# A change to a kernel

A Trainium2 kernel in Tile. Each change is traced through the code before it is run; then its result is given, and at the end why.

## The inputs

From the reference program:

~~~python
D_MODEL = 1024
BATCH = 1
SEQ = 512
DEPTH = 1
DEC_BATCH = 1
DEC_SEQ = 512
PAST_LEN = 128
PLE_DIM = 256
M_HEADS = 4
M_QK = 128
M_V = 256
M_CHUNK = 64
M_CONV = 5
A_HEADS = 8
A_NOPE = 128
A_ROPE = 64
A_V = 128
Q_LORA = 256
KV_LORA = 256
ROPE_THETA = 10000.0
Q_BLOCK = 128
D_FF = -(-(8 * D_MODEL) // (3 * 256)) * 256
EPS = 1e-6
M_QK_W = 2 * M_HEADS * M_QK
M_V_W = M_HEADS * M_V
M_GATE_W = 4 * M_HEADS
MERGE_W = 2 * D_MODEL
IN_SIZES = (M_QK_W, M_V_W, M_V_W, M_GATE_W, Q_LORA, KV_LORA, A_ROPE, MERGE_W)
IN_W = M_QK_W + 2 * M_V_W + M_GATE_W + Q_LORA + KV_LORA + A_ROPE + MERGE_W
kernel_name = "hybrid_mlstm_mla_encoder"
_drawn_inputs = setup_inputs
def setup_inputs(seed: int = 0) -> dict:
    key = jax.random.key(seed)
    ks = jax.random.split(key, 32)
    def nrm(k, shape, scale):
        return jax.random.normal(k, shape, jnp.float32) * scale
    def gain(k, shape):
        return 1.0 + 0.05 * jax.random.normal(k, shape, jnp.float32)
    i_bias = nrm(ks[10], (DEPTH, 2 * M_HEADS), 0.1)
    f_bias = 3.0 + nrm(ks[11], (DEPTH, 2 * M_HEADS), 0.5)
    return {
        "x_prompt": nrm(ks[0], (BATCH, SEQ, D_MODEL), 1.0),
        "x_sample": nrm(ks[1], (DEC_BATCH, DEC_SEQ, D_MODEL), 1.0),
        "p_prompt": nrm(ks[2], (DEPTH, BATCH, SEQ, PLE_DIM), 1.0),
        "p_sample": nrm(ks[3], (DEPTH, DEC_BATCH, DEC_SEQ, PLE_DIM), 1.0),
        "g_mix": gain(ks[4], (DEPTH, D_MODEL)),
        "w_in": nrm(ks[5], (DEPTH, D_MODEL, IN_W), D_MODEL ** -0.5),
        "b_gate": jnp.concatenate([i_bias, f_bias], axis=-1),
        "conv_w": nrm(ks[6], (DEPTH, M_CONV, M_QK_W), M_CONV ** -0.5),
        "g_mhead": gain(ks[7], (DEPTH, M_V_W)),
        "w_mo": nrm(ks[8], (DEPTH, M_V_W, D_MODEL), M_V_W ** -0.5),
        "g_q": gain(ks[9], (DEPTH, Q_LORA)),
        "w_uq": nrm(ks[12], (DEPTH, Q_LORA, A_HEADS * (A_NOPE + A_ROPE)), Q_LORA ** -0.5),
        "g_kv": gain(ks[13], (DEPTH, KV_LORA)),
        "w_ukv": nrm(ks[14], (DEPTH, KV_LORA, A_HEADS * (A_NOPE + A_V)), KV_LORA ** -0.5),
        "w_ao": nrm(ks[15], (DEPTH, A_HEADS * A_V, D_MODEL), (A_HEADS * A_V) ** -0.5),
        "w_out": nrm(ks[16], (DEPTH, D_MODEL, D_MODEL), D_MODEL ** -0.5),
        "g_ffn": gain(ks[17], (DEPTH, D_MODEL)),
        "w_gate": nrm(ks[18], (DEPTH, D_MODEL, D_FF), D_MODEL ** -0.5),
        "w_up": nrm(ks[19], (DEPTH, D_MODEL, D_FF), D_MODEL ** -0.5),
        "w_down": nrm(ks[20], (DEPTH, D_FF, D_MODEL), D_FF ** -0.5),
        "w_ple": nrm(ks[21], (DEPTH, PLE_DIM, D_MODEL), PLE_DIM ** -0.5),
        "w_ple_gate": nrm(ks[22], (DEPTH, D_MODEL, D_MODEL), D_MODEL ** -0.5),
        "g_final": gain(ks[23], (D_MODEL,)),
    }
def setup_inputs(seed=0):
    import zlib
    import numpy as np
    out = dict(_drawn_inputs(seed))
    spreads = {}
    factors = {'g_mhead': 17.293, 'g_q': 8.0, 'g_kv': 8.0, 'g_ffn': 6.006}
    for name, (base, spread) in spreads.items():
        noise = np.random.default_rng([zlib.crc32(name.encode()), seed]).standard_normal(out[name].shape)
        drawn = base * np.exp(spread * noise) if base else spread * noise
        out[name] = __import__('jax').numpy.asarray(drawn.astype(out[name].dtype))
    for name, factor in factors.items():
        out[name] = (out[name] * factor).astype(out[name].dtype)
    return out
~~~

## The kernel

This version passes the check below. Parts that the changes do not touch are left out, as marked.

~~~python
from contextlib import ExitStack
import concourse.bass as bass
import concourse.tile as tile
from concourse import mybir
from concourse._compat import with_exitstack
F32 = mybir.dt.float32
F32R = mybir.dt.float32r
I32 = mybir.dt.int32
AF = mybir.ActivationFunctionType
ALU = mybir.AluOpType
PSUM = bass.MemoryType.PSUM
DRAM = bass.MemoryType.DRAM
P = 128
T = 512
NB = T // P
G = 2
D = 1024
KD = D // P
# ... lines 19 to 26 left out
COLS = dict(
# ... lines 28 to 37 left out
for _i in range(2):
    W8[f"cq{_i}"] = 25 + _i
# ... lines 40 to 54 left out
def encoder_kernel(ctx: ExitStack, tc: tile.TileContext, a):
# ... lines 56 to 69 left out
    V, S, E, GP = (Engine(e) for e in (nc.vector, nc.scalar, nc.tensor, nc.gpsimd))
    cp = ctx.enter_context(tc.tile_pool(name="const", bufs=1))
    sm = ctx.enter_context(tc.tile_pool(name="sm", bufs=1))
    dr = ctx.enter_context(tc.tile_pool(name="dr", bufs=1, space=DRAM))
    ids = [0]
    def nm(s):
        ids[0] += 1
        return f"{s}_{ids[0]}"
    class Slots:
        def __init__(self, name, side=None, **bufs):
            self.ctx = ExitStack()
            self.pool = self.ctx.enter_context(tc.tile_pool(name=name, bufs=1, side=side, reuse_waits="tile"))
            self.bufs = bufs
        def __call__(self, tag, n, dt=F32, shape=(P, T)):
            return self.pool.tile(list(shape), dt, name=nm(n), tag=tag, bufs=self.bufs[tag])
        def close(self):
            self.ctx.close()
    WP = Slots("WP", wst=2, whi=2, wlo=2)
    EV = Slots("EV", ch=2, bk=2)
    class Banks:
        def __init__(self, name, bufs, tags):
            self.ctx = ExitStack()
            self.pool = self.ctx.enter_context(tc.tile_pool(name=name, bufs=1, space=PSUM, reuse_waits="tile"))
            self.bufs = bufs
            self.tags = {n: t for t, ns in tags.items() for n in ns.split()}
        def __call__(self, n):
            t = self.tags[n]
            return self.pool.tile([P, T], F32, name=nm(n), tag=t, bufs=self.bufs[t])
    pb = [None]
    def banks(name, bufs, **tags):
        if pb[0]:
            pb[0].ctx.close()
        pb[0] = Banks(name, bufs, tags) if name else None
    def bank(n="mm"):
        return pb[0](n)
    banks("P1", dict(mm=3, sc=2, tp=2, bc=1), mm="mm", sc="sT nm", tp="ssc tpc vtp ht", bc="rbc")
# ... lines 106 to 117 left out
    S.activation(out=first, in_=one, func=AF.Copy, scale=one)
    rcol = [cp.tile([P, 2 * NB], F32, name=f"rcol{g}") for g in range(G)]
    hg = cp.tile([P, 8], F32, name="hg")
    V.tensor_scalar(out=hg, in0=cols[:, 24:32], scalar1=0.5, scalar2=None, op0=ALU.mult)
# ... lines 122 to 140 left out
        whi, wlo = w
        bk = bank(bn)[:, tok]
# ... lines 143 to 153 left out
    def rsqrt(src, n, scale):
        w = 8 if n <= 8 else 32
        def tl(k, dt=F32, bufs=2):
            return sm.tile([P, w], dt, name=nm(k), tag=f"{k}{w}", bufs=1 if w != 8 or k in ("ri", "ru", "rv") else bufs)[:, :n]
        v = tl("rv") if w == 8 else src
        V.tensor_scalar(out=v, in0=src, scalar1=scale, scalar2=EPS, op0=ALU.mult, op1=ALU.add)
        sh = tl("ri", I32)
        V.tensor_scalar(out=sh, in0=v.bitcast(I32), scalar1=1, scalar2=None, op0=ALU.logical_shift_right)
        y0 = tl("ry", I32) if w == 8 else sh
        V.tensor_scalar(out=y0, in0=sh, scalar1=-1, scalar2=MAGIC, op0=ALU.mult, op1=ALU.add)
        y = y0.bitcast(F32)
        t = tl("rt")
        V.tensor_tensor(out=t, in0=y, in1=y, op=ALU.mult)
        V.tensor_tensor(out=t, in0=t, in1=v, op=ALU.mult)
        t2 = tl("ru")
        V.scalar_tensor_tensor(out=t2, in0=t, scalar=-10.0 / 3, in1=t, op0=ALU.add, op1=ALU.mult)
        y1 = tl("rx") if w == 8 else y
        V.scalar_tensor_tensor(out=y1, in0=t2, scalar=5.0, in1=y, op0=ALU.add, op1=ALU.mult)
        t = tl("rt")
        V.tensor_tensor(out=t, in0=y1, in1=y1, op=ALU.mult)
        V.scalar_tensor_tensor(out=t, in0=t, scalar=-27.0 / 1024, in1=v, op0=ALU.mult, op1=ALU.mult)
        y2 = tl("rw") if w == 8 else t2
        V.scalar_tensor_tensor(out=y2, in0=t, scalar=0.5625, in1=y1, op0=ALU.add, op1=ALU.mult)
        return y2
    def sumsq(pc, sqs, b0=0, nb=NB):
        for i in range(nb):
            for k, q in enumerate(sqs):
                E.matmul(
                    pc[:, 2 * i : 2 * i + 2], q[:, (b0 + i) * P : (b0 + i + 1) * P], ones[:, 0:2],
                    start=k == 0, stop=k == len(sqs) - 1,
                )
    def spread(r, diag, b0=0, nb=NB):
        rh = sm.tile([P, 8], F32R, name=nm("rh"), tag="rh", bufs=2)[:, 0 : 2 * nb]
        V.tensor_copy(out=rh, in_=r)
        rl = sm.tile([P, 8], F32, name=nm("rl"), tag="rl", bufs=2)[:, 0 : 2 * nb]
        V.tensor_tensor(out=rl, in0=r, in1=rh.bitcast(F32), op=ALU.subtract)
        bc = bank("rbc")[:, b0 * P : (b0 + nb) * P]
# ... lines 191 to 200 left out
    def spread_f32(r, b0=0, nb=NB, bn="rbc"):
        bc = bank(bn)
        for i in range(nb):
            E.matmul(
                bc[:, (b0 + i) * P : (b0 + i + 1) * P], r[:, 2 * i : 2 * i + 1].to_broadcast([P, P]), ident,
                start=True, stop=True,
            )
        return bc[:, b0 * P : (b0 + nb) * P]
    def rstd_bank(sqs, n, sl, keep=None, b0=0, nb=NB):
        pc = bank("ssc")
        sumsq(pc, sqs, b0, nb)
# ... lines 212 to 214 left out
        return spread(r, lambda: sl("tr", "diag", F32R), b0, nb)
    class SumSq:
        def __init__(self, sl, tag):
            self.sl, self.tag, self.sq = sl, tag, []
        def add(self, src, keep=False, tok=slice(0, T)):
            q = self.sl(self.tag, "sq")
            S.activation(out=q[:, tok], in_=src[:, tok], func=AF.Square)
            if self.sq and not keep:
                V.tensor_tensor(out=self.sq[0][:, tok], in0=self.sq[0][:, tok], in1=q[:, tok], op=ALU.add)
            else:
                self.sq.append(q)
        def rstd_bank(self, n, b0=0, nb=NB):
            return rstd_bank(self.sq, n, self.sl, None, b0, nb)
    def gsplit(src, gcol, sl, tag, n):
        hi = sl(tag, n + "h", F32R)
        S.activation(out=hi, in_=src, func=AF.Copy, scale=gcol)
        lo = sl(tag, n + "l", F32R)
        V.scalar_tensor_tensor(out=lo, in0=src, scalar=gcol, in1=hi.bitcast(F32), op0=ALU.mult, op1=ALU.subtract)
# ... lines 233 to 235 left out
    MC = Slots("MC", b1=2)
# ... lines 237 to 249 left out
    def raw(bk, sl=LAT):
# ... lines 251 to 256 left out
    wst, wq = (WP("wst", "wst", F32, (P, 1024)) for _ in range(2))
# ... lines 258 to 322 left out
    def hproj(w, g, out, bk=None):
        V.tensor_tensor(out=out, in0=rs1[g], in1=proj1(w, h[g]) if bk is None else bk, op=ALU.mult)
# ... lines 325 to 330 left out
        V.tensor_tensor(out=s, in0=early["gate", g], in1=rs1[g], op=ALU.mult)
        S.activation(out=s, in_=s, func=AF.Identity, bias=col("b_gate"))
# ... lines 333 to 358 left out
    V.scalar_tensor_tensor(out=u, in0=lf, scalar=-1.0, in1=lf, op0=ALU.mult, op1=ALU.min)
    S.activation(out=u, in_=u, func=AF.Exp)
    V.tensor_scalar(out=z, in0=u, scalar1=2.0, scalar2=None, op0=ALU.add)
    V.reciprocal(out=z, in_=z)
    V.tensor_tensor(out=z, in0=u, in1=z, op=ALU.mult)
    V.tensor_tensor(out=u, in0=z, in1=z, op=ALU.mult)
    V.tensor_scalar(out=q, in0=u, scalar1=1.0 / 17, scalar2=None, op0=ALU.mult)
    for n in (15, 13, 11, 9, 7, 5, 3):
        V.scalar_tensor_tensor(out=q, in0=q, scalar=1.0 / n, in1=u, op0=ALU.add, op1=ALU.mult)
    V.scalar_tensor_tensor(out=q, in0=q, scalar=1.0, in1=z, op0=ALU.add, op1=ALU.mult)
    V.tensor_scalar(out=lf, in0=lf, scalar1=0.0, scalar2=None, op0=ALU.min)
    V.scalar_tensor_tensor(out=lf, in0=q, scalar=-2.0, in1=lf, op0=ALU.mult, op1=ALU.add)
# ... lines 371 to 378 left out
        V.tensor_copy(out=dst[0:32], in_=src[0:32])
        V.tensor_copy(out=dst[32:64], in_=src[32:64, ::-1])
# ... lines 381 to 388 left out
    V.tensor_tensor_scan(out=b, data0=rmask, data1=rf, initial=0.0, op0=ALU.mult, op1=ALU.add)
    A = [row(f"A{d}") for d in range(NB)]
    V.tensor_tensor(out=A[0], in0=ri, in1=b, op=ALU.subtract)
    M = row("M")
    mprev = sm.tile([64, 4], F32, name="mprev")
# ... lines 394 to 414 left out
    V.tensor_tensor(out=em, in0=b, in1=M, op=ALU.add)
    S.activation(out=em, in_=em, func=AF.Exp, scale=-1.0)
    V.tensor_scalar(out=M, in0=M, scalar1=-1.0, scalar2=None, op0=ALU.mult)
# ... lines 418 to 435 left out
    def mlstm_proj(hd):
        qk = [[None, None] for _ in range(G)]
        for qi, nme in enumerate(["q", "k"]):
            w = w8(f"{nme}{hd}")
            ch = 4 * qi + hd
            for g in range(G):
# ... lines 442 to 444 left out
                S.activation(out=acc, in_=bk, func=AF.Copy, scale=cw[2])
# ... lines 446 to 451 left out
                S.activation(out=bk, in_=acc, func=AF.Tanh, scale=0.5)
# ... lines 453 to 456 left out
        for g in range(G):
# ... lines 458 to 471 left out
            for i in range(NB):
# ... lines 473 to 475 left out
                S.activation(out=hi_, in_=src, func=AF.Copy, scale=sc)
# ... lines 477 to 481 left out
        for g in range(G):
            (qh, ql), (kh, kl) = qk[g]
            st = []
            for j in range(NB):
# ... lines 486 to 491 left out
                S.activation(out=s, in_=bk, func=AF.Copy, scale=0.25 * P**-0.5)
# ... lines 493 to 495 left out
        for c in range(2):
            w = w8(f"o{2 * hd + c}")
            for g in range(G):
                to[g][c] = hproj(w, g, M1("to", "to"))
                S.activation(out=to[g][c], in_=to[g][c], func=AF.Tanh, scale=0.5)
                hc = hg[:, 2 * hd + c : 2 * hd + c + 1]
                S.activation(out=to[g][c], in_=to[g][c], func=AF.Identity, scale=hc, bias=hc)
        mst[hd] = (sts, va, to)
    def mlstm_chain(hd, g):
# ... lines 505 to 507 left out
        ssq = sm.tile([P, NB], F32, name=nm("ssm"), tag="ssm", bufs=2)
        dn = sm.tile([P, 2 * NB], F32, name=nm("dn"), tag="dn", bufs=2)
        rc = sm.tile([P, 2 * NB], F32, name=nm("rc"), tag="rc", bufs=2)
        for d in range(2):
            rw = 32 * d + 4 * g + hd
            b0 = EV("bk", "b0")
            nc.sync.dma_start(b0, nmd[rw : rw + 1].to_broadcast([P, T]))
            b1 = MC("b1", "b1")
            GP.tensor_tensor(
                out=b1.rearrange("p (a b) -> p a b", a=NB), in0=b0.rearrange("p (a b) -> p a b", a=NB),
# ... lines 518 to 523 left out
            for j in range(NB):
                blocks = range(j, NB) if d == 0 else range(0, j + 1)
                for n, i in enumerate(blocks):
                    src = b1 if i == j else b0
# ... lines 528 to 538 left out
            for i in range(NB):
                js = list(range(0, i + 1)) if d == 0 else list(range(i, NB))
                bk = bank("nm")[:, 0:258]
# ... lines 542 to 556 left out
                V.reciprocal(out=rc[:, e : e + 1], in_=dn[:, e : e + 1])
                if d == 0:
                    S.activation(out=hm[:, i, :], in_=bk[:, 0:256], func=AF.Copy, scale=rc[:, e : e + 1])
                else:
                    V.scalar_tensor_tensor(
                        out=hm[:, i, :], in0=bk[:, 0:256], scalar=rc[:, e : e + 1], in1=hm[:, i, :],
# ... lines 563 to 575 left out
    def lat_norms():
        pairs = [(n, gn, g) for n, gn in (("ckv", "g_kv"), ("cq", "g_q")) for g in range(G)]
# ... lines 578 to 584 left out
        ro = sm.tile([P, 32], F32, name="ro")
# ... lines 586 to 590 left out
        for j, (n, gn, g) in enumerate(pairs):
            c = slice(8 * j, 8 * j + 8)
            V.scalar_tensor_tensor(
                out=r[:, c], in0=r[:, c], scalar=SCALE if n == "cq" else 1.0, in1=rcol[g], op0=ALU.mult, op1=ALU.mult
# ... lines 595 to 609 left out
    def merge_gate(name, dst, c):
        w = w8(f"{name}{c}")
        for g in range(G):
            t = hproj(w, g, EV("bk", "tg"))
            S.activation(out=t, in_=t, func=AF.Tanh, scale=0.5)
# ... lines 615 to 621 left out
    banks("P2", dict(pj=2, sc=3, tp=2, av=1), pj="mm pj", sc="sc", tp="pt", av="av")
# ... lines 623 to 625 left out
    for n in ("cq", "ckv"):
# ... lines 627 to 649 left out
    nc.sync.dma_start(cos, a["cos"])
    sin = Q.pool.tile([P, T], F32, name="sin")
    nc.sync.dma_start(sin, a["sin"])
    def rope_steps(t, s):
        for i in range(2):
            f, o = slice(64 * i, 64 * i + 64), slice(64 - 64 * i, 128 - 64 * i)
            yield V.tensor_tensor(out=s[o], in0=t[f], in1=sin[f], op=ALU.mult)
        yield V.tensor_tensor(out=t, in0=t, in1=cos, op=ALU.mult)
        yield V.tensor_tensor(out=t, in0=t, in1=s, op=ALU.add)
    kst = []
    for g in range(G):
        gs = AX("rt", "gs")
        for i in range(4):
            nc.sync.dma_start(gs[32 * i : 32 * i + 32], gsd[g][32 * (i // 2) : 32 * (i // 2) + 32])
        for _ in rope_steps(gs, AX("rt", "rs")):
            pass
        kh = Q.pool.tile([P, T], F32R, name=f"kh{g}")
        kl = Q.pool.tile([P, T], F32R, name=f"kl{g}")
        S.copy(kh, gs)
        lo_of(kl, gs, kh)
        kst.append((kh, kl))
    halves_ = [(hd, g) for hd in range(AH) for g in range(G)]
    NU = len(halves_)
    was, wload, qn, kn, vn, vts, rots, rsteps, qst, att = ({} for _ in range(10))
    def wa_load(hd):
        wload[hd] = WP("wst", "wst", F32, (P, 1024))
        nc.sync.dma_start(wload[hd][:, 0:768], a["wa"][hd])
    QK, RO = slice(256, 768), slice(0, 256)
    def wa_hi(hd, c):
        if hd not in was:
            was[hd] = [WP(n, n, F32R, (P, 1024)) for n in ("whi", "wlo")]
        S.copy(was[hd][0][:, c], wload[hd][:, c])
    def wa_lo(hd, c):
        hi, lo = was[hd]
        lo_of(lo[:, c], wload[hd][:, c], hi[:, c])
    def wa_split(hd, c):
        wa_hi(hd, c)
        wa_lo(hd, c)
    def rot_proj(m, g):
        t, w = AX("rt", "rp"), AX("rt", "rs")
        S.copy(t, proj1(was[max(2 * m - 1, 0)], lat["cq"][g], 2, 0, "pj"))
        rots[m, g] = (t, w)
        rsteps[m, g] = rope_steps(t, w)
    def rot(m, g, n):
        for _ in range(n):
            next(rsteps[m, g])
    def rot_hi(m, g):
        t, w = rots[m, g]
        S.copy(w.bitcast(F32R), t)
    def rot_lo(m, g):
        t, w = rots[m, g]
        V.tensor_tensor(out=t.bitcast(F32R), in0=t, in1=w, op=ALU.subtract)
    def rot_put(m, g):
        t, w = rots[m, g]
        qst[m, g] = [Q("qst", "qs", F32R) for _ in range(2)]
        for i, st in enumerate(qst[m, g]):
            for b in range(4):
                f = 32 * i + 64 * (b // 2)
                nc.sync.dma_start(st.bitcast(F32)[32 * b : 32 * b + 32], (w, t)[b % 2][f : f + 32])
    def proj_hi(to, u, n, off):
        hd, g = halves_[u]
        bk = proj1(was[hd], lat[n][g], 2, off, "pj")
        hi = Q("qkv", "qh", F32R)
        S.copy(hi, bk)
        to[u] = (hi, Q("qkv", "ql", F32R), bk)
    def proj_lo(to, u):
        hi, lo, bk = to[u]
        lo_of(lo, bk, hi)
    def v_load(u):
        hd, g = halves_[u]
        vt = vts[u] = Q("vt", "avt")
        c = hd % 4 * P
        nc.sync.dma_start(vt.rearrange("p (a b) -> p a b", a=NB), vd[g][hd // 4].rearrange("a p c -> p a c")[:, :, c : c + P])
    def v_split(u):
        vn[u] = [Q("qkv", n, F32R) for n in ("vh", "vl")]
        S.copy(vn[u][0], vts[u])
        lo_of(vn[u][1], vts[u], vn[u][0], V if u == NU - 1 else GP)
    def score(u, i):
        hd, g = halves_[u]
        if i == 0:
            att[u] = dict(
                mx=sm.tile([P, NB], F32, name=nm("mx"), tag="mx", bufs=2),
                den=sm.tile([P, NB], F32, name=nm("den"), tag="den", bufs=2),
                rc=sm.tile([P, NB], F32, name=nm("rc4"), tag="rc4", bufs=1),
                bk={}, p={}, tp={},
            )
        x, c, q2 = att[u], slice(i * P, (i + 1) * P), qst[hd // 2, g][hd % 2]
        bk = x["bk"][i] = bank("sc")
        E.matmul(bk, qn[u][0][:, c], kn[u][0], start=True, stop=False)
        E.matmul(bk, qn[u][0][:, c], kn[u][1], start=False, stop=False)
        E.matmul(bk, q2[:, c], kst[g][0], start=False, stop=False)
        E.matmul(bk, q2[:, c], kst[g][1], start=False, stop=False)
        E.matmul(bk, qn[u][1][:, c], kn[u][0], start=False, stop=True)
        V.tensor_reduce(out=x["mx"][:, i : i + 1], in_=bk, axis=mybir.AxisListType.X, op=ALU.max, negate=True)
    def expo(u, i):
        x = att[u]
        p = x["p"][i] = Q("p", "p")
        S.activation(
            out=p, in_=x["bk"][i], func=AF.Exp, bias=x["mx"][:, i : i + 1], accum_out=x["den"][:, i : i + 1]
        )
# ... lines 750 to 756 stand in the diff
            x["ph"] = Q("ph", "aph", F32R, (P, NB, T))
            x["pl"] = Q("pl", "apl", F32R, (P, NB, T))
        tp = bank("pt")
        for j in range(NB):
            E.transpose(tp[:, j * P : (j + 1) * P], x["p"][i][:, j * P : (j + 1) * P], ident)
        x["tp"][i] = tp.rearrange("p (a b) -> p a b", a=NB)
        S.copy(x["ph"][:, :, i * P : (i + 1) * P], x["tp"][i])
    def turn_lo(u, i):
        x, c = att[u], slice(i * P, (i + 1) * P)
        lo_of(x["pl"][:, :, c], x["tp"][i], x["ph"][:, :, c])
    def sums_row(u):
        hd, g = halves_[u]
        x = att[u]
        tp = bank("pt")
        E.transpose(tp[0:NB, 0:P], x["rc"], ident)
        rb = x["rb"] = Q("rb", "rb")
        S.copy(rb[0:NB, 0:P], tp[0:NB, 0:P])
        GP.dma_start(rsd[g][hd], rb[0:NB, 0:P])
        GP.dma_start(rb, rsd[g][hd].rearrange("a p -> (a p)")[None, :].to_broadcast([P, T]))
    def weigh(u):
        x, (vh, vl) = att[u], vn[u]
        ob = x["ob"] = bank("av")
        for j in range(NB):
            c = slice(j * P, (j + 1) * P)
            E.matmul(ob, vh[:, c], x["ph"][:, j], start=j == 0, stop=False)
            E.matmul(ob, vl[:, c], x["ph"][:, j], start=False, stop=False)
        for j in range(NB):
            E.matmul(ob, vh[:, j * P : (j + 1) * P], x["pl"][:, j], start=False, stop=j == NB - 1)
    def weighed(u):
        hd, g = halves_[u]
        x = att[u]
        o = EV("ch", "oz")
        if u >= EVEN:
            S.copy(o, x["ob"])
        else:
            V.tensor_tensor(out=o, in0=x["ob"], in1=x["rb"], op=ALU.mult)
        GP.dma_start(ozd[g][hd], o)
    def load(src, sl=EV, tag="bk", n="ld"):
        t = sl(tag, n)
        nc.sync.dma_start(t, src)
        return t
    late = {}
    NAMES = ("P1", "P2", "P7", "P6", "P5", "Q4", "P3")
    def op(name, n, dt):
        return (H if name in ("P1", "P2", "P7", "P6") else late["OP"])("h", n, dt)
    class Ops:
        def __init__(self, raw, tmp, sums):
            self.raw, self.tmp, self.sums = raw, tmp, sums
            self.r, self.t, self.x = {}, {}, {}
        def get(self, n, k):
            if (n, k) not in self.r:
                self.r[n, k] = self.raw({"a": 0, "b": 1, "c": 0, "d": 1}[n], k + 4 * (n in "cd"))
            return self.r[n, k]
        def part(self, name, k):
            if name in ("P1", "P2", "P3"):
                return self.get({"P1": "a", "P2": "c", "P3": "d"}[name], k)
            add = self.sums(name).tensor_tensor
            if name == "P7":
                t = self.t[k] = self.tmp() or self.get("b", k)
                add(out=t, in0=self.get("b", k), in1=self.get("d", k), op=ALU.subtract)
            elif name == "P6":
                t = self.t[k]
                add(out=t, in0=t, in1=self.get("a", k), op=ALU.subtract)
            elif name == "P5":
                t = self.get("a", k)
                add(out=t, in0=t, in1=self.get("b", k), op=ALU.subtract)
            elif k in self.t:
                t = self.t[k]
                add(out=t, in0=t, in1=self.get("c", k), op=ALU.add)
            else:
                t = self.get("c", k)
                add(out=t, in0=t, in1=self.get("a", k), op=ALU.subtract)
                add(out=t, in0=t, in1=self.get("d", k), op=ALU.subtract)
            return t
        def need(self, name, ks=range(4)):
            x = self.x.setdefault(name, [])
            for k in ks:
                if len(x) == k:
                    src = self.part(name, k)
                    hi = op(name, "xh", F32R)
# ... lines 837 to 851 left out
    class Seven:
# ... lines 853 to 863 left out
        def weights(self, name):
# ... lines 865 to 867 left out
            elif name == "P2":
                src = a12
            elif name == "P7":
# ... lines 871 to 873 left out
            elif name == "P6":
                self.adds.tensor_tensor(out=a11, in0=a11, in1=a21, op=ALU.add)
                src = a11
            elif name == "P5":
                src = a21
            elif name == "Q4":
# ... lines 880 to 884 left out
        def product(self, name):
# ... lines 886 to 890 left out
            b, first = {"P1": ("b1", 1), "P6": ("b1", 0), "P5": ("b1", 0), "P3": ("b1", 0), "P2": ("b0", 1),
                        "P7": ("b2", 1), "Q4": ("b2", 0)}[name]
# ... lines 893 to 895 left out
            sk = dict(skip_group_check=True)
# ... lines 897 to 903 left out
    def chain(quads, head=False, look=4):
# ... lines 905 to 909 left out
            len(quads) - 3: ("P6", "+P1", "P5", "+P2", "Q4", "P3"),
            len(quads) - 2: ("P6", "P7", "P5", "+P1", "Q4", "P3"),
            len(quads) - 1: ("P6", "P7", "P5", "P2", "Q4", "P3"),
        }
        for i in range(1 if head else 0, len(quads)):
            for n in ends.get(i, full):
                if n[0] != "+":
                    order.append((i, n))
                elif i + 1 < len(quads):
                    order.append((i + 1, n[1:]))
        made = {}
        def make(i):
            if i not in made:
                made[i] = quads[i][1]()
        for at, (q, n) in enumerate(order):
            for i, m in order[at : at + look + 1]:
                quads[i][0].need(m)
            for i, _ in order[at : at + 2]:
                make(i)
            made[q].product(n)
    def outputs(put):
        keep = {}
        def out(name, bk):
            if name in ("P1", "P6", "P5"):
                t = late["OP"]("ev", "u")
                S.copy(t, bk["b1"])
                keep[name] = t
            if name in ("P2", "P5", "Q4"):
                t = keep[{"P2": "P1", "P5": "P5", "Q4": "P6"}[name]]
                b = bk["b0" if name == "P2" else "b2"]
                V.tensor_tensor(out=t, in0=b, in1=t, op=ALU.add if name == "P2" else ALU.subtract)
                put({"P2": (0, 0), "P5": (1, 1), "Q4": (1, 0)}[name], t)
            if name == "P3":
                put((0, 1), bk["b1"])
        return out
    evn = [0]
    def ev4(n):
        evn[0] += 1
        return EV(("ch", "bk")[evn[0] % 2], n)
    def load4(src):
        t = ev4("ld")
        nc.sync.dma_start(t, src)
        return t
    stage = [(H, "rs"), (H, "rs"), (EV, "bk"), (EV, "bk")]
    raws = [0]
    def hraw(g, k):
        raws[0] += 1
        return load(hzd[g][k], *stage[raws[0] % 4])
    hops = Ops(hraw, None, lambda n: V)
    hops.tmp = lambda: None
    z1d = [[dr.tile([P, T], F32, name=f"z1d{g}_{c}") for c in range(KD)] for g in range(G)]
    def put_z(c):
        def put(at, t):
            cc, g = c + 4 * at[0], at[1]
            m = load4(tmd[g][cc])
            V.scalar_tensor_tensor(out=m, in0=m, scalar=1.0, in1=t, op0=ALU.add, op1=ALU.mult)
            nc.sync.dma_start(z1d[g][cc], m)
        return put
    def pair(kind, c, ops, put):
        e = V if (kind, c) in (("mo", 0), ("mo", 3), ("ao", 0)) else GP
        srcs = [a["w8"][W8[f"{kind}{i}"]] for i in (c, c + 4)]
        return ops, lambda: Seven(srcs, 4, ops, outputs(put), e)
    wa_load(0)
    wa_split(0, RO)
    wa_split(0, QK)
    for g in range(G):
        rot_proj(0, g)
    for to, n, off in ((kn, "ckv", 512), (qn, "cq", 256)):
        proj_hi(to, 0, n, off)
        proj_lo(to, 0)
    for g in range(G):
        rot(0, g, 4)
        rot_hi(0, g)
        rot_lo(0, g)
        rot_put(0, g)
    for _ in range(BULK[1]):
        merge_gate(*bulk.pop(0))
    was.clear()
    v_proj(0)
    wa_load(0)
# ... lines 990 to 996 stand in the diff
    def hop_hi(n, src):
        hi, lo = op(n, "xh", F32R), op(n, "xl", F32R)
        S.copy(hi, src)
        hops.x.setdefault(n, []).append((hi, lo))
        hlo[n] = (lo, src, hi)
    def hop_lo(n):
        lo_of(*hlo[n])
    hop_load(0)
    v_load(0)
    pinned[0] = True
    for u in range(NU + 1):
        now, then, nxt, last = u < NU, u > 0, u + 1 < NU, u == NU - 1
        m, r = u // 4, u % 4
        more = m < 3
        todo_ = {}
        def fill(slot):
            for f, *args in todo_.get(slot, ()):
                f(*args)
        if now and r == 0:
            p7 = [None]
            def p7_sum():
                p7[0] = hops.part("P7", m)
            todo_ = {
                "a": [(p7_sum,)],
                "mid": [(hop_hi, "P1", hops.part("P1", m)), (hop_hi, "P2", hops.part("P2", m))],
                "d": [(hop_lo, "P1")],
                "e": [(hop_lo, "P2")],
                "late": [(lambda: hop_hi("P7", p7[0]),)],
                "f": [(hop_lo, "P7")],
            }
            if more:
                todo_["mid"].insert(0, (wa_hi, 2 * m + 1, RO))
                todo_["d"].insert(0, (wa_lo, 2 * m + 1, RO))
                todo_["end"] = [(rot_proj, m + 1, 0)]
                if m == 0:
                    todo_["late"].append((wa_hi, 1, QK))
                    todo_["f"].append((wa_lo, 1, QK))
        if more and r == 1:
            todo_ = {
                "a": [(rot, m + 1, 0, 1)],
                "b": [(rot, m + 1, 0, 1)],
                "c": [(rot, m + 1, 0, 1)],
                "d": [(rot, m + 1, 0, 1)],
                "late": [(rot_hi, m + 1, 0), (wa_hi, 2 * m + 2, QK)],
                "f": [(wa_lo, 2 * m + 2, QK)],
                "end": [(rot_proj, m + 1, 1)],
            }
        if more and r == 2:
            todo_ = {
                "a": [(rot_lo, m + 1, 0)],
                "b": [(rot, m + 1, 1, 1)],
                "c": [(rot, m + 1, 1, 1)],
                "d": [(rot, m + 1, 1, 2)],
# ... lines 1050 to 1056 stand in the diff
            def p6_lo():
                hop_lo("P6")
                if m < 3:
                    hop_load(m + 1)
            todo_ = {"a": [(p6_sum,)], "mid": [(lambda: hop_hi("P6", p6[0]),)], "d": [(p6_lo,)]}
            if more:
                todo_["b"] = [(rot_lo, m + 1, 1)]
                todo_["late"] = [(wa_hi, 2 * m + 3, QK)]
# ... lines 1065 to 1071 stand in the diff
        if then:
            odd(u - 1, 3)
        fill("a")
        if now:
            expo(u, 0)
            score(u, 1)
        if nxt and more and r in (0, 2):
            wa_load(2 * m + 2 + r // 2)
# ... lines 1080 to 1097 stand in the diff
        odd(u, 1)
        fill("mid")
        fill("d")
        if last:
# ... lines 1102 to 1137 stand in the diff
        if u == NU - 2:
            QL.close()
            X2 = Slots("X2", "right", x=16)
    pinned[0] = False
    hops.r, hops.t, hops.sums = {}, {}, lambda n: GP
    hops.raw = lambda g, k: load(hzd[g][k], X2, "x")
# ... lines 1144 to 1150 stand in the diff
            z = load4(z1d[g][cc])
            y = load(tad[g][cc], late["OP"] if c == 0 else X2, "sg" if c == 0 else "x")
            V.scalar_tensor_tensor(out=y, in0=y, scalar=1.0, in1=t, op0=ALU.add, op1=ALU.mult)
            V.tensor_tensor(out=y, in0=y, in1=z, op=ALU.add)
            yr[g][cc] = y
        return put
    oops = Ops(lambda g, k: load(ozd[g][k], X2, "x"), lambda: late["OP"]("ev", "t"), lambda n: V)
    chain(
        [pair("mo", c, hops, put_z(c)) for c in range(4)] + [pair("ao", c, oops, put_y(c)) for c in range(4)],
    )
    y = [[None] * KD for _ in range(G)]
    for g in range(G):
        for k in (0, 4, 1, 5, 2, 6, 3, 7):
            t = yr[g][k]
            hi = H("h", "yh", F32R)
            S.activation(out=hi, in_=t, func=AF.Copy, scale=0.5)
            lo = H("h", "yl", F32R)
            V.scalar_tensor_tensor(out=lo, in0=t, scalar=0.5, in1=hi.bitcast(F32), op0=ALU.mult, op1=ALU.subtract)
            y[g][k] = (hi, lo)
    OP = late["OP"]
    banks("P3", dict(mm=5, tp=1, bc=2), mm="mm", tp="ssc", bc="rbc")
    class Sl:
        def __call__(self, tag, n, dt=F32, shape=(P, T)):
            return OP("ev" if tag in ("ch", "tr") else "h", n, dt, shape)
    sl = Sl()
    x2 = [[None] * KD for _ in range(G)]
    ss = [SumSq(sl, "tr") for _ in range(G)]
    pc, r2, rs2 = {}, {}, {}
    def sums(g, b0=0, nb=NB):
        pc[g] = bank("ssc")
        sumsq(pc[g], ss[g].sq, b0, nb)
    def inv(g, nb=NB):
        r2[g] = rsqrt(pc[g][:, 0 : 2 * nb], 2 * nb, 1.0 / D)
    def hn(g, k):
        t = OP("h", "hn")
        V.scalar_tensor_tensor(out=t, in0=x2[g][k], scalar=col("g_ffn", k), in1=rs2[g], op0=ALU.mult, op1=ALU.mult)
        return t
    h2 = Ops(hn, lambda: OP("ev", "t"), lambda n: V)
    def spread2(g):
        rs2[g] = spread_f32(r2[g])
    def out_proj(g, c, w, mid=None):
        bk = proj1(w, y[g], mid=mid)
        x = load(a[f"x{g}"][c], X2, "x", "x2")
        V.tensor_tensor(out=x, in0=x, in1=bk, op=ALU.add)
        x2[g][c] = x
        ss[g].add(x)
    for c in range(KD):
        out_proj(0, c, w8(f"out{c}"))
    pp, wple = [], []
    w = w8("out0")
    for c in range(KD):
        nxt = w8(f"out{c + 1}") if c < KD - 1 else None
        pinned[0] = c == KD - 1
        out_proj(1, c, w, {0: lambda: sums(0), 1: lambda: spread2(0)}.get(c))
        w = nxt
        if c == 0:
            inv(0)
        if 2 <= c < 6:
            h2.need("P1", [c - 2])
            h2.need("P2", [c - 2])
        if c == 3:
            pp = [[split(load(a[f"p{g}"][k], OP, "ev"), OP, "h", "pl") for k in range(2)] for g in range(G)]
        if c == 5:
            st = [load(a["wple"][i // 2][:, i % 2 * T : i % 2 * T + T], OP, "ev") for i in range(4)]
            wpn[0] = 2
            wple.append(wsplit(st[0]))
    emd = [[dr.tile([P, T], F32, name=f"emd{g}_{c}") for c in range(KD)] for g in range(G)]
    todo = [(c, g) for c in range(KD) for g in range(G)]
    emn = [0]
    def em_tile():
        sl_, tag = ((OP, "sg"), (EV, "ch"), (OP, "sg"), (EV, "bk"))[emn[0] % 4]
        emn[0] += 1
        return sl_(tag, "em")
    def emb(n):
        for _ in range(n):
            c, g = todo.pop(0)
            while len(wple) < min(4, c // 2 + 2):
                i = len(wple)
                wple.append(wsplit(st[i]))
            t = em_tile()
# ... lines 1231 to 1247 left out
    banks("PF", dict(b0=2, b1=3, b2=2, sp=1), b0="b0", b1="b1", b2="b2", sp="sp")
# ... lines 1249 to 1254 left out
    def gate_up(f1, f2):
# ... lines 1256 to 1260 left out
        def up(at, t):
# ... lines 1262 to 1264 left out
            if len(ac) == 4:
# ... lines 1266 to 1271 left out
                for n, t_ in zip(NAMES, (a_, c_, t3, t2, t1, t4, d_)):
                    actd[f1, n] = dr.tile([P, T], F32, name=nm("actd"))
# ... lines 1274 to 1291 left out
    def add_to(c1, c2):
        def put(to, b, op=ALU.add):
            V.tensor_tensor(out=to, in0=to, in1=b, op=op)
        def out(name, bk):
            if name == "P1":
                put(x2[0][c1], bk["b1"])
            elif name == "P2":
                put(x2[0][c1], bk["b0"])
            elif name == "P6":
                put(x2[0][c2], bk["b1"], ALU.subtract)
            elif name == "P5":
                put(x2[1][c2], bk["b1"], ALU.subtract)
                put(x2[1][c2], bk["b2"])
            elif name == "Q4":
                put(x2[0][c2], bk["b2"])
            elif name == "P3":
                put(x2[1][c1], bk["b1"])
# ... lines 1309 to 1330 left out
    banks("P4", dict(mm=5, tp=1, bc=2), mm="mm", tp="ssc", bc="rbc")
# ... lines 1332 to 1341 left out
        bk = bank()[:, tok]
# ... lines 1343 to 1352 left out
    def embed(c, g, bk, tok=slice(0, T), bp=None, keep=False):
        bp = load(emd[g][c], OP, "h") if bp is None else bp
        t, x = sl("h", "pt")[:, tok], x2[g][c][:, tok]
        S.activation(out=t, in_=bk, func=AF.Tanh, scale=0.5)
        V.scalar_tensor_tensor(out=t, in0=t, scalar=1.0, in1=bp[:, tok], op0=ALU.add, op1=ALU.mult)
        V.scalar_tensor_tensor(out=x, in0=t, scalar=0.5, in1=x, op0=ALU.mult, op1=ALU.add)
        ss[g].add(x2[g][c], keep, tok)
    def finish(g, cs, b0=0, nb=NB):
        tok, n = slice(b0 * P, (b0 + nb) * P), nb * P
# ... lines 1362 to 1374 left out
    def scaled(g, cs, b0, nb):
        n = nb * P
        xg = WP("wst", "xg", F32, (P, 1024))[:, 0 : len(cs) * n]
        for i, c in enumerate(cs):
            S.activation(
                out=xg[:, i * n : (i + 1) * n], in_=x2[g][c][:, b0 * P : b0 * P + n], func=AF.Copy,
                scale=col("g_final", c),
            )
        return xg
    def last_out(g, cs, xg, b0, nb):
        n, k = nb * P, len(cs)
        tok = slice(b0 * P, b0 * P + n)
        x3_ = xg.rearrange("p (c t) -> p c t", c=k)
        V.tensor_tensor(out=x3_, in0=x3_, in1=rs2[g][:, None, :].to_broadcast([P, k, n]), op=ALU.mult)
        nc.sync.dma_start(a[f"out{g}"][cs[0] : cs[0] + k][:, :, tok].rearrange("c p t -> p c t"), x3_)
    def spread3(g, b0=0, nb=NB):
        rs2[g] = spread_f32(r2[g], b0, nb)
# ... lines 1392 to 1399 left out
    last, cs = None, list(range(LEAD, KD - 2))
    for s, c in enumerate(cs):
        nxt = halves(c + 1)
        bk = proj2(w, x3[1], mid=(lambda: sums(0)) if s == 0 else (lambda: spread3(0)) if s == 1 else None)
        if s == 0:
            inv(0)
        if last:
            embed(*last)
        if s >= 2:
            finish(0, [2 * s - 4, 2 * s - 3])
        last = (c, 1, bk)
        w = nxt
# ... lines 1412 to 1415 left out
    bk = [proj2(ws[0], x3[1], toks[0])]
    embed(*last)
# ... lines 1418 to 1449 left out
    banks(None, None)
LEAD = 2
# ... lines 1452 to 1455 left out
EVEN = 14
def _layout(inputs):
# ... lines 1458 to 1513 left out
    d = dict(
# ... lines 1515 to 1535 left out
~~~

## The check

Each version is built for the chip and then run in the instruction-level simulator with its race detector on. The run must end, and the outputs must be finite and agree with the reference within bounds. A version can fail by a data race, a semaphore race, a deadlock, NaN or inf, wrong values, a read of memory that it has not written, or a refusal by the build. The simulator fills memory that was never written with NaN and refuses most reads of bytes that still belong to an earlier tile. Tile gives a tile its slot at its first write; tiles of one tag take their slots in the order in which the code first writes them, while other ready work may be reordered; a deadlock over slots is found when the kernel is built.

## Change 1, to the kernel above

~~~diff
--- before.py
+++ after.py
@@ -750,7 +750,7 @@
     def even(u, i):
         x = att[u]
         V.reciprocal(out=x["rc"][:, i : i + 1], in_=x["den"][:, i : i + 1])
-        V.tensor_scalar(out=x["p"][i], in0=x["p"][i], scalar1=x["rc"][:, i : i + 1], scalar2=None, op0=ALU.mult)
+        S.activation(out=x["p"][i], in_=x["p"][i], func=AF.Copy, scale=x["rc"][:, i : i + 1])
     def turn(u, i):
         x = att[u]
         if i == 0:
@@ -990,7 +990,7 @@
     wa_split(0, QK)
     v_proj(1)
     wa_load(1)
-    hlo = {}
+    hlo, evened = {}, set()
     def hop_load(k):
         for x in "acbd":
             hops.get(x, k)
@@ -1050,7 +1050,7 @@
                 "late": [(rot_hi, m + 1, 1)],
                 "end": [(rot_put, m + 1, 0)],
             }
-        if now and r == 3:
+        if (more and r == 3) or (m == 3 and r == 1):
             p6 = [None]
             def p6_sum():
                 p6[0] = hops.part("P6", m)
@@ -1065,7 +1065,8 @@
                 todo_["f"] = [(wa_lo, 2 * m + 3, QK)]
                 todo_["end"] = [(rot_put, m + 1, 1)]
         def odd(v, i):
-            if EVEN <= v < NU:
+            if EVEN <= v < NU and (v, i) not in evened:
+                evened.add((v, i))
                 even(v, i)
         if now:
             score(u, 0)
@@ -1080,18 +1081,17 @@
         fill("b")
         if then:
             turn(u - 1, 3)
+        odd(u, 0)
         if now:
             expo(u, 1)
         if then:
             if u - 1 < EVEN:
                 V.reciprocal(out=att[u - 1]["rc"], in_=att[u - 1]["den"])
             turn_lo(u - 1, 3)
-        odd(u, 0)
         fill("c")
         if nxt:
             proj_hi(kn, u + 1, "ckv", 512)
             proj_lo(kn, u + 1)
-        if nxt:
             v_load(u + 1)
         if then and u - 1 < EVEN:
             sums_row(u - 1)
@@ -1102,36 +1102,40 @@
             score(u, 2)
         if then:
             weigh(u - 1)
-        if now:
+        if last:
+            expo(u, 2)
+            weighed(u - 1)
+            v_split(u)
+            score(u, 3)
+            odd(u, 2)
+            expo(u, 3)
+            odd(u, 3)
+            for i in range(NB - 1):
+                turn(u, i)
+                turn_lo(u, i)
+        elif now:
             v_split(u)
             turn(u, 0)
-            if last:
-                expo(u, 2)
             turn_lo(u, 0)
-            score(u, 3 if last else 2)
+            score(u, 2)
             turn(u, 1)
-            expo(u, 3 if last else 2)
+            expo(u, 2)
             turn_lo(u, 1)
-        if last:
+            odd(u, 2)
+            fill("e")
+            proj_hi(qn, u + 1, "cq", 256)
+            fill("late")
+            score(u, 3)
+            proj_lo(qn, u + 1)
+            turn(u, 2)
+            expo(u, 3)
+            turn_lo(u, 2)
+            if then:
+                weighed(u - 1)
+            fill("f")
+            fill("end")
+        else:
             weighed(u - 1)
-        odd(u, 2)
-        fill("e")
-        if nxt:
-            proj_hi(qn, u + 1, "cq", 256)
-        fill("late")
-        if now and not last:
-            score(u, 3)
-        if nxt:
-            proj_lo(qn, u + 1)
-        if now:
-            turn(u, 2)
-            if not last:
-                expo(u, 3)
-            turn_lo(u, 2)
-        if then and not last:
-            weighed(u - 1)
-        fill("f")
-        fill("end")
         if u == 12:
             AX.close()
             WX = Slots("WX", "right", wst=2, s3=2, wp=1)
@@ -1144,7 +1148,7 @@
     Q.close()
     late["OP"] = Slots("OP", h=24, sg=4, ev=8)
     yr = [[None] * KD for _ in range(G)]
-    banks("PF", dict(b0=2, b1=3, b2=2, sp=1), b0="b0", b1="b1", b2="b2", sp="sp")
+    banks("PF", dict(b1=3, b0=2, b2=2, sp=1), b0="b0", b1="b1", b2="b2", sp="sp")
     def put_y(c):
         def put(at, t):
             cc, g = c + 4 * at[0], at[1]
~~~

### Trace

1. The hunks, in order.
 - `even`: the scaling of `x["p"][i]` moves from VectorE to a ScalarE Copy with a `[P,1]` scale (tags `p`, `rc4`).
 - `evened`: a new Python set.
 - The P6 block: its guard changes from r == 3 for every m to r == 3 for m < 3 and r == 1 for m == 3 (`hops.t`, the `h` tag).
 - `odd`: skips pairs already in `evened`.
 - `odd(u, 0)` moves above `expo(u, 1)`, and so above `V.reciprocal(out=att[u - 1]["rc"], ...)` (tag `rc4`). `v_load` joins the `nxt` block above it.
 - The tail of the loop body is split into last / now / else (tags `p`, `qkv`, `ph`, `pl`, `ch`; banks `sc`, `pt`, `av`).
 - `banks("PF", ...)`: the dict order b1, b0, b2, sp. The counts still total 3+2+2+1 = 8 banks.

2. Is the new `even` legal, and is its data there? Input and output are the SBUF fp32 tile `p`, and the scale is `rc[:, i:i+1]`, written by `V.reciprocal` one line earlier. The Trainium skill's ScalarE page gives out = func(scale * in + bias) with per-partition pointer operands. V to S is a cross-engine dependency on a tile, which Tile orders. In-place access with equal patterns keeps each element at its own address. Closed.

3. Can `evened` lose or repeat a scaling? EVEN = 14 and NU = 16.
 - u = 14 calls (14,0), (14,1), (14,2); u = 15 starts with `odd(14, 3)`.
 - u = 15 then calls (15,0), (15,1), and in the last branch (15,2), (15,3).
 - At u = 16, `odd(15, 3)` finds its pair in the set and skips, and `odd(16, ...)` fails `v < NU`.
 Each pair is scaled once, after its `expo` and before its `turn`. In the last branch `turn` covers i = 0, 1, 2, and `turn(15, 3)` runs at u = 16. Closed.

4. Does P6 at u = 13 have its operand? `part("P6", 3)` reads `self.t[k]`, set by `p7_sum` in slot "a" of u = 12. P7's hi copy and `hop_lo("P7")` run in "late" and "f" of u = 12, before P6 overwrites `t` at u = 13. The earlier branch for r == 1 needs `more`, which is false at m = 3, so nothing is overwritten. At u = 15 `todo_` is empty, so the last branch loses no work by omitting the "e", "late", "f" and "end" fills. For m = 3 the `h` requests stay in the order P1, P2, P7, P6. Closed.

5. The last branch, u = 15. `weighed(14)` follows `weigh(14)`, and the `av` bank (1) is next wanted at u = 16. `expo(15, 2)` and `expo(15, 3)` now stand before `turn(15, 0)` in the code. If `p` has few slots, does this alone lock? `expo(15, 2)` would wait for the transposes of `turn(15, 0)` to free p(15,0). Those need p(15,0) scaled and a `pt` bank, neither of which comes from `expo(15, 2)`. Other ready work may go ahead, so this branch by itself gives no cycle. Any ordering that `pinned` adds is in left-out lines.

6. The moved `odd(u, 0)` at u = 14. The tile is `rc=sm.tile([P, NB], ..., tag="rc4", bufs=1)`: one slot, taken at the first write rather than at the `tile()` call in `score(u, 0)`.
 - Up to unit 13, `rc` is written whole by `V.reciprocal(out=att[u - 1]["rc"], ...)` in the following trip. At u = 13 that is rc(12), read by `sums_row(12)`; `odd(13, 0)` does nothing. No trouble there.
 - At u = 14, the before code writes rc(13) first and then rc(14) through `odd(14, 0)`. rc(14) waits only for the transpose in `sums_row(13)`, which depends on rc(13).
 - After the change, `odd(14, 0)` writes column 0 of rc(14) first, and rc(13) is first written afterwards. Order within the tag gives the single slot to rc(14).

7. When does rc(14) give the slot back? Only after its last accessor, `even(14, 3)`: its `V.reciprocal` on column 3 and the ScalarE Copy that reads it. That call is `odd(u - 1, 3)` at the start of u = 15. So rc(13), and `E.transpose(tp[0:NB, 0:P], x["rc"], ident)` in `sums_row(13)`, must wait for work a whole trip later in the code.

8. Does that later work depend on rc(13)? `even(14, 3)` needs `expo(14, 3)`, which needs `score(14, 3)` and a slot of tag `p`.
 - `sc` has 3 banks; the fourth score reuses the bank read by `expo(14, 0)`. That gives no edge back.
 - `pt` tiles are first written in code order: `turn(13, 3)`, `sums_row(13)`, `turn(14, 0)`, `turn(14, 1)`, `turn(14, 2)`. With `sums_row(13)` stalled on rc(13), `turn(14, 0)` cannot take its `pt` bank ahead of it.
 - p(14,0) is freed only by the transposes of `turn(14, 0)`. With 2 slots of `p`, `expo(14, 2)` already stalls; with 3, `expo(14, 3)` stalls.
 The cycle is rc(13) → release of rc(14) → `even(14, 3)` → `expo(14, 3)` → slot of p(14,0) → `turn(14, 0)` → `pt` order → `sums_row(13)` → rc(13).

9. How many slots has `p`? The line that makes `Q` is left out. In the before code's ordinary trip, p(u-1,3) is turned before `expo(u, 1)`, p(u,0) and p(u,1) before `expo(u, 2)`, and p(u,2) before `expo(u, 3)`. Two slots therefore serve it. With four or more, p(14,3) would need no turned slot, and rc(13) would merely come late. Any program order imposed on VectorE would close the cycle regardless, because the waiting reciprocal for rc(13) stands ahead of the one in `even(14, 3)`. That wrapper too is left out.

10. Remaining places. `v_load` merely merges two identical `nxt` guards. The `PF` dict changes order, not counts; all eight banks are still named. `odd(u, 0)` still follows `expo(u, 0)`, so its `den` column is written.

11. Weighing. No step shows wrong values, an unordered access or an unwritten read. The fault found is the inverted first-write order on the one-slot tag `rc4` at u = 14. It holds the slot across the trip, and through `sums_row(13)` and the `pt` order it blocks the turns that free `p`. Slot cycles are found when the kernel is built, before any value is computed. The doubt is the unseen count of `p` and the unseen ordering wrapper. The forecast is a deadlock over slots.

Verdict before the run: it deadlocks (chance of passing: 13 in 100).

### Result

The version deadlocked.

~~~text
DeadlockException: Deadlock detected!
Tile wst_1562_8731 (needed by I-8732, InstDMACopy from kernel.py::859) is waiting for a slot of tag 'wst' of pool 'WP' (bufs=2); all of that tag's slots are held by wst_1490_8433, wst_1533_8571.
Tile wst_1561_8729 (needed by I-8730, InstDMACopy from kernel.py::859) is waiting for a slot of tag 'wst' of pool 'WX' (bufs=2); all of that tag's slots are held by wst_1491_8435, wst_1534_8573.
Tile wp_1554_8670 (needed by I-8671, InstTensorCopy from kernel.py::849) is waiting for a slot of tag 'wp' of pool 'WX' (bufs=1); all of that tag's slots are held by wp_1515_8515.
Tile wp_1537_8593 (needed by I-8594, InstTensorCopy from kernel.py::849) is waiting for a slot of tag 'wlo' of pool 'WP' (bufs=2); all of that tag's slots are held by wlo_1361_7878, wp_1511_8491.
Tile ld_1560_8725 (needed by I-8726, InstDMACopy from kernel.py::951) is waiting for a slot of tag 'bk' of pool 'EV' (bufs=2); all of that tag's slots are held by ld_1513_8508, ld_1553_8666.
Tile wp_1535_8576 (needed by I-8577, InstTensorCopy from kernel.py::849) is waiting for a slot of tag 'whi' of pool 'WP' (bufs=2); all of that tag's slots are held by whi_1360_7877, wp_1492_8437.
Tile rc4_1406_8050 (needed by I-8202, InstReciprocal from kernel.py::66) is waiting for a slot of tag 'rc4' of pool 'sm' (bufs=1); all of that tag's slots are held by rc4_1438_8175.
If the tiles on a line above must be live at the same time, raise bufs= for their tag or give some of them another tag.
  line 1536, in kernel: with tile.TileContext(nc, schedule_with_timeline_sim=True) as tc:
~~~

## Trying a fix

Steps 6 to 8 found it. The last tile line is theirs: rc4_1406_8050 is rc(13), waiting at I-8202, the moved-past reciprocal; rc4_1438_8175 is rc(14), written first by `odd(14, 0)` and holding the only slot (bufs=1). The rc(13) write has to come first.

~~~diff
--- before.py
+++ after.py
@@ -1082,10 +1082,10 @@
         if then:
             turn(u - 1, 3)
+            if u - 1 < EVEN:
+                V.reciprocal(out=att[u - 1]["rc"], in_=att[u - 1]["den"])
         odd(u, 0)
         if now:
             expo(u, 1)
         if then:
-            if u - 1 < EVEN:
-                V.reciprocal(out=att[u - 1]["rc"], in_=att[u - 1]["den"])
             turn_lo(u - 1, 3)
         fill("c")
~~~

rc(13) now takes the slot first and rc(14) waits only for the transpose in `sums_row(13)`, which needs nothing from unit 14's scaling. `expo(14, 1)` may now queue behind that wait, but `turn(13, 3)` and `proj_hi` ahead of the transpose do not need it. No tile is added. The remaining risk is a fault in the rewritten last trip or in the unseen slot counts, hidden until now; the printed order shows no cycle there. Chance of passing: 82 in 100.

The patched version passed the check.

The pass confirms that the first-write order on `rc4` was the fault, and it bears out the rewritten last trip as it stands; the patched version was not run on a chip. The patch cures the fault. It keeps `odd(u, 0)` above `expo(u, 1)` and every other hunk, and gives up only `odd(14, 0)` going ahead of unit 13's reciprocal and transpose. A second `rc4` slot is another place to mend.

## Why change 1 failed

A one-slot tag goes to the tile that the code writes first, whatever the order of the `tile()` calls, and is released only after that tile's last use. The reciprocal printed before `odd(u, 0)` made unit 13 the first writer and protected these lines. Which edge leads from unit 13's stalled `rc` back to `even(14, 3)` is not named. It is likely a VectorE order, if `pinned[0] = True` imposes one. Another candidate is the `pt` order, which leads back through the slots of `p` where `p` has too few of them. The lines that would tell these two apart are left out.

On a chip. The build stops while the instructions are being ordered, so no program exists and nothing reaches a chip.

The trace in hindsight. The forecast was right. Steps 6 and 7 decided it, and both hold.

The route in step 8 through the slots of `p` rested on the left-out `Q` line. The message lists no waiting `p` tile, so that route is unconfirmed; the VectorE order in step 9 fits better, but its wrapper is left out too.

Settled: the doubt whether rc(13) "would merely come late", since the build found a deadlock. Settled for this check as well: step 5's claim on the last branch, because the patched version passes with `expo(15, 2)` and `expo(15, 3)` still ahead of `turn(15, 0)` in the code.

To carry over. When a write to all or part of a tile moves above the first write of another tile of the same tag, list the first writes of that tag in code order at the trip where the two units meet, here u = 14, count them against its slots, and follow what the earlier holder still needs before its release.
